# A change to a kernel

A Trainium2 kernel in Tile. Each change is traced through the code before it is run; then its result is given, and at the end why.

## The inputs

From the reference program:

~~~python
D_MODEL = 1024
BATCH = 1
SEQ = 2048
DEPTH = 1
MEM_LEN = 256
HEAD_DIM = 64
CHUNK = 128
A_GROUPS = 4
A_WIDTH = D_MODEL // 2
A_GROUP_W = A_WIDTH // A_GROUPS
SWA_HEADS = 4
SWA_KV_HEADS = 2
SWA_WIDTH = SWA_HEADS * HEAD_DIM
SWA_KV_WIDTH = SWA_KV_HEADS * HEAD_DIM
WINDOW = 128
MEM_HEADS = 4
MEM_WIDTH = MEM_HEADS * HEAD_DIM
MIX_WIDTH = A_WIDTH + SWA_WIDTH + MEM_WIDTH
IN_WIDTH = 2 * A_WIDTH + SWA_WIDTH + 2 * SWA_KV_WIDTH + MEM_WIDTH + MIX_WIDTH
N_BUCKETS = 32
MAX_DISTANCE = 128
EPS = 1e-6
NEG = -1e30
MIX_WIDTH_2 = D_MODEL
MLSTM_WIDTH = D_MODEL // 2
MLSTM_HEADS = 4
MLSTM_HEAD_DIM = MLSTM_WIDTH // MLSTM_HEADS
CHUNK_2 = 64
CONV_WIDTH = 4
POOL_WIDTH = MIX_WIDTH_2 - MLSTM_WIDTH
POOL_WINDOWS = (2, 4, 8, 16)
POOL_GROUP = POOL_WIDTH // len(POOL_WINDOWS)
N_IN = 4 * MLSTM_WIDTH + 2 * MLSTM_HEADS + POOL_WIDTH
XATTN_HEADS = 4
XATTN_HEAD_DIM = D_MODEL // XATTN_HEADS
N_EXPERTS = 16
N_GROUPS = 4
EXPERTS_PER_GROUP = N_EXPERTS // N_GROUPS
TOP_K = 2
def setup_inputs(seed=0):
    out = dict(first_inputs(seed))
    for name, value in second_inputs(seed + 1).items():
        if name != "x":
            out[name + "_2"] = value
    return out
def setup_inputs(seed=0):
    import zlib
    import numpy as np
    out = dict(_drawn_inputs(seed))
    spreads = {}
    factors = {'mem_norm_g': 7.748,
     'v_norm_g': 9.734,
     'v_norm_b': 26.083,
     'attn_sinks': 49.182,
     'b_i_2': 64.0,
     'head_norm_g_2': 6.259,
     'pool_scale_2': 2.85,
     'router_bias_2': 3.036,
     'ln_moe_b_2': 2.853,
     'b_spatial': 3.306,
     'rel_bias': 4.768}
    for name, (base, spread) in spreads.items():
        noise = np.random.default_rng([zlib.crc32(name.encode()), seed]).standard_normal(out[name].shape)
        drawn = base * np.exp(spread * noise) if base else spread * noise
        out[name] = __import__('jax').numpy.asarray(drawn.astype(out[name].dtype))
    for name, factor in factors.items():
        out[name] = (out[name] * factor).astype(out[name].dtype)
    return out
~~~

## The kernel

This version passes the check below. Parts that the changes do not touch are left out, as marked.

~~~python
import math
from contextlib import ExitStack
import numpy as np
import concourse.bass as bass
from concourse.bass import ds
import concourse.tile as tile
from concourse import mybir
from concourse._compat import with_exitstack
from concourse.masks import make_identity
F32 = mybir.dt.float32
F32R = mybir.dt.float32r
BF16 = mybir.dt.bfloat16
I32 = mybir.dt.int32
AF = mybir.ActivationFunctionType
OP = mybir.AluOpType
AX = mybir.AxisListType
D = 1024
S = 2048
T = 512
NSB = S // T
NI = T // 128
NTILE = S // 128
EPS = 1e-6
LN_EPS = 1e-5
ALPHA = 2.0 ** 0.25
C0 = math.sqrt(2.0 / math.pi)
C1 = C0 * 0.044715
BIGNEG = -1e30
MLS = 128 ** -0.5
HL_KB, LONG_KB, SHORT_KB = 40, 40, 20
MR_KB = 28
POOL_FIRST = 1
MANUAL = "Activation", "DVE"
ORDER = tuple(range(16))
FINAL = 15,
BLOCKS = 2, 2, 2, 2, 3, 2, 2, 3, 2, 2, 3, 3, 3, 3, 3, 2
def f32(ap):
    return ap.bitcast(F32)
def bcast_rows(ap, n, p=128):
    return bass.AP(tensor=ap.tensor, offset=ap.offset, ap=[[0, p], [1, n]])
@with_exitstack
def model(ctx, tc, A, out, taps=None, nsb=NSB, upto=9):
    nc = tc.nc
    taps = taps or {}
    PE, ACT, DVE, POOL, SP = nc.tensor, nc.scalar, nc.vector, nc.gpsimd, nc.sync
    const = ctx.enter_context(tc.tile_pool(name="const", bufs=1))
    dram = ctx.enter_context(tc.tile_pool(name="dram", bufs=1, space=bass.MemoryType.DRAM))
    ps = ctx.enter_context(tc.tile_pool(name="ps", bufs=1, space=bass.MemoryType.PSUM))
    def view(t, shape):
        n = int(np.prod(shape[1:]))
        t = t[:shape[0], 0:n]
        if len(shape) > 2:
            names = "abcd"[:len(shape) - 1]
            t = t.rearrange(f"p ({' '.join(names)}) -> p {' '.join(names)}",
                            **{c: v for c, v in zip(names[:-1], shape[1:])})
        return t
    def ring(name, kb, mem=None):
        size = int(kb * 256)
        if mem is None:
            mem = const.tile([128, size], F32, name=name)
        at = [0]
        def take(shape=None):
            if shape is None:
                at[0] = 0
                return None
            n = int(np.prod(shape[1:]))
            o = at[0] if at[0] + n <= size else 0
            at[0] = o + n
            return view(mem[:, o:o + n], shape)
        return take
    def rotate(tiles):
        n = [0]
        def take(shape):
            n[0] += 1
            return view(tiles[(n[0] - 1) % len(tiles)], shape)
        return take
    def partition(mem, *kbs):
        ends = [sum(kbs[:j + 1]) for j in range(len(kbs))]
        return [ring("", kb, mem[:, int((e - kb) * 256):int(e * 256)]) for kb, e in zip(kbs, ends)]
    rounded = const.tile([128, (64 + HL_KB) * 256], F32R, name="rounded")
    BIGH, BIGL, HL = partition(rounded, 32, 32, HL_KB)
    work = const.tile([128, (20 + SHORT_KB + LONG_KB) * 256], F32, name="work")
    RAW, XIN, XR, SHORT, LT = partition(work, 8, 8, 4, SHORT_KB, LONG_KB)
    banks = [ps.tile([128, 512], F32, name=f"bank{j}") for j in range(8)]
    turns = {"acc": rotate(banks[0:3]), "tr": rotate(banks[3:5]), "at": rotate(banks[5:8])}
    junk = const.tile([128, D], BF16, name="junk")
    def acc(n=512):
        return turns["acc"]((128, n))
    def trb():
        return turns["tr"]((128, 512))
    def atb(shape=(128, 512)):
        return turns["at"](shape)
    def T4(shape=(128, 1024)):
        return SHORT(shape)
    def T2(shape=(128, 512)):
        return SHORT(shape)
    def bigpair():
        return BIGH((128, 8, T)), BIGL((128, 8, T))
    def wpair(w):
        return HL((128, w)), HL((128, w))
    raws = [LT]
    def rawload(src, w):
        raw = raws[-1]((128, w))
        SP.dma_start(raw, src)
        return raw
    small = {}
    def sml(shape, name, dt=F32, bufs=3):
        key = (name, tuple(shape))
        if key not in small:
            small[key] = rotate([const.tile([shape[0], int(np.prod(shape[1:]))], dt, name=f"{name}{j}")
                                 for j in range(bufs)])
        return small[key](shape)
    def xin(src):
        t = XIN((128, D))
        SP.dma_start(t, src)
        return t
    ident = const.tile([128, 128], F32, name="ident")
    make_identity(nc, ident)
    ones = const.tile([128, 128], F32, name="ones")
    DVE.memset(ones, 1.0)
    mhalf = const.tile([128, 4], F32, name="mhalf")
    DVE.memset(mhalf, -0.5)
    def cload(name, shape, src=None):
        t = const.tile(list(shape), F32, name="c_" + name)
        SP.dma_start(t, A[name] if src is None else src)
        return t
    def rowload(name, n=D):
        t = LT((128, n))
        SP.dma_start(t, bcast_rows(A[name], n))
        return t
    def split(hi, lo, src, lo_eng=None, hi_eng=None):
        if hi_eng is DVE:
            DVE.tensor_copy(hi, src)
        else:
            ACT.copy(hi, src)
        return (lo_eng or DVE).tensor_sub(lo, src, f32(hi))
    def wload(src, w, lo_eng=None, into=None):
        raw = rawload(src, w)
        hi, lo = into or wpair(w)
        split(hi, lo, raw, lo_eng)
        return hi, lo
    def mm(o, l, r, start, stop):
        PE.matmul(o, l, r, start=start, stop=stop)
    def mm3(o, lh, ll, rh, rl, start, stop):
        mm(o, lh, rh, start, False)
        mm(o, lh, rl, False, False)
        mm(o, ll, rh, False, stop)
    def rstd_pow(src, eps, name, scale=1.0, n=1, bufs=3, then=None):
        v = sml([128, n], name + "v")
        POOL.tensor_scalar(v, src, scale, eps, op0=OP.mult, op1=OP.add)
        r = sml([128, n], name, bufs=bufs)
        d = POOL.tensor_tensor(r, v, mhalf[:, :n], op=OP.pow)
        if then:
            then(d)
        return r
    pending = []
    def defer(fn):
        pending.append(fn)
    def step():
        for fn in [pending.pop(0) for _ in range(len(pending))]:
            fn()
    def fm_group(chunks, ms, xh, xl, use, n=T, before=None, into=None):
        for m in (range(ms) if isinstance(ms, int) else ms):
            hi, lo = wload(chunks[m], 1024, into=into)
            if before:
                before(m)
            a = acc(n)
            for k in range(8):
                sl = slice(k * 128, (k + 1) * 128)
                mm3(a, hi[:, sl], lo[:, sl], xh[:, k, 0:n], xl[:, k, 0:n], k == 0, k == 7)
            step()
            use(m, a)
    def tm_group(chunks, W, xh, xl, use, before=None):
        ws = [wload(chunks[kc], 2 * W) for kc in range(4)]
        for t in range(NI):
# ... lines 176 to 198 left out
    wxa = dram.tile([2, 4, 128, 1024], F32, name="wxa")
    wvw = dram.tile([2, 4, 128, 1024], F32, name="wvw")
# ... lines 201 to 248 left out
    POOL.tensor_scalar(vgc, vgc, 0.25, 0.0, op0=OP.mult, op1=OP.add)
    b1d = dram.tile([3, 128, 1024], F32, name="b1d")
    wspT = T2((128, 4, 128))
    SP.dma_start(wspT, A["w_spT"])
    POOL.affine_select(wspT, wspT, pattern=[[0, 4], [1, 128]], compare_op=OP.is_ge, fill=0.0,
                       base=0, channel_multiplier=-1)
    BR = T2((128, 4, 128))
# ... lines 256 to 261 left out
    DVE.tensor_scalar(BR, BR, 0.25, None, op0=OP.mult)
# ... lines 263 to 266 left out
    POOL.affine_select(bias, bias, pattern=[[0, 4], [-1, 256]], compare_op=OP.is_ge, fill=BIGNEG,
                       base=128, channel_multiplier=1)
    POOL.affine_select(bias, bias, pattern=[[0, 4], [1, 256]], compare_op=OP.is_ge, fill=BIGNEG,
                       base=-1, channel_multiplier=-1)
    SP.dma_start(b1d[1], bias.rearrange("p a b -> p (a b)"))
    sink = const.tile([128, 4], F32, name="sink")
    SP.dma_start(sink, bcast_rows(A["sinks"], 4))
    nsink = const.tile([128, 4], F32, name="nsink")
    DVE.tensor_scalar(nsink, sink, -1.0, None, op0=OP.mult)
    sks = const.tile([128, 2 * (128 + T)], F32, name="sks")
# ... lines 277 to 281 left out
    def rms_rows(src):
        ssq = sml([128, 1], "ssq")
        ACT.activation(junk, src, AF.Square, accum_out=ssq)
        r = rstd_pow(ssq, EPS, "rrms", scale=1.0 / D)
        ACT.activation(src, src, AF.Copy, scale=r)
        return src
# ... lines 288 to 306 left out
    if x1d is None:
        x1d = dram.tile([S, D], F32, name="x1d")
    def gelu2(a):
        s = T2()
        ACT.activation(s, a, AF.Square)
        POOL.tensor_scalar(s, s, C1, C0, op0=OP.mult, op1=OP.add)
        DVE.tensor_tensor(s, s, a, op=OP.mult)
        ACT.activation(s, s, AF.Tanh)
        DVE.scalar_tensor_tensor(s, s, 1.0, a, op0=OP.add, op1=OP.mult)
        return s
    def silu2(a, dst=None):
        s = T2()
        ACT.activation(s, a, AF.Tanh, scale=0.5)
        if dst is None:
            dst = s
        DVE.scalar_tensor_tensor(dst, s, 1.0, a, op0=OP.add, op1=OP.mult)
        return dst
    def normed(sb):
# ... lines 325 to 338 left out
        R = T2()
# ... lines 340 to 348 left out
    def block1(sb, hh, hl, fill=None):
# ... lines 350 to 361 left out
        def use_qkv(m, a):
            if m < 2:
                ACT.copy(sqT[:, m, :], a)
            elif m == 2:
                ACT.copy(skT[:, 128:128 + T], a)
            else:
                svT = T2()
                ACT.copy(svT, a)
                p = trb()
                for i in range(NI):
                    PE.transpose(p[:, i * 128:(i + 1) * 128], svT[:, i * 128:(i + 1) * 128], ident)
                ACT.copy(svt[:, 1:, :], p.rearrange("p (a b) -> p a b", a=NI))
# ... lines 374 to 378 left out
        def attention(i):
# ... lines 380 to 382 left out
            L = T4((128, 4, 256))
# ... lines 384 to 406 left out
            def pv(P, h0, vs):
                PT = T4((128, 8, 128))
# ... lines 409 to 420 left out
            P = T4((128, 4, 256))
# ... lines 422 to 436 left out
            def values():
                pv(L, 0, lambda h, j: svt[:, i + j, (h // 2) * 64:(h // 2) * 64 + 64])
                pv(P, 4, lambda h, j: mvt[:, j, h * 64:h * 64 + 64])
                defer(gated)
            def gated():
                yf = yt.rearrange("p a b -> p (a b)")
                p = trb()
                for q in range(4):
                    PE.transpose(p[:, q * 128:(q + 1) * 128], yf[:, q * 128:(q + 1) * 128], ident)
                y = T2((128, 4, 128))
                DVE.tensor_tensor(y, p.rearrange("p (a b) -> p a b", a=4), zz[:, :, ts], op=OP.mult)
                split(yh[:, 4:8, ts], yl[:, 4:8, ts], y, POOL)
            defer(values)
        def at_step(where):
            return lambda j: [attention(i) for i, w in where.items() if w == j]
        def use_av(i, a):
# ... lines 453 to 460 left out
            for q in range(4):
                DVE.tensor_scalar(vn[:, q * 128:(q + 1) * 128], g[:, q * 128:(q + 1) * 128],
                                  mv[:, q, 0:1], rs[:, q:q + 1], op0=OP.subtract, op1=OP.mult)
            def mixed():
                sp = atb((128, 4, 128))
                for q in range(4):
                    mm(sp[:, q, :], vn[:, q * 128:(q + 1) * 128], wspT[:, q, :], True, True)
                for q in range(4):
                    DVE.scalar_tensor_tensor(ya[:, q, i * 128:(i + 1) * 128], sp[:, q, :], vgc[:, q:q + 1],
                                             BR[:, q, :], op0=OP.mult, op1=OP.add)
# ... lines 471 to 473 left out
        def use_au(m, a):
            g = gelu2(a)
            POOL.tensor_tensor(ya[:, m, :], ya[:, m, :], g, op=OP.mult)
        def use_za(m, a):
            g = silu2(a)
            POOL.tensor_tensor(g, g, ya[:, m, :], op=OP.mult)
            split(yh[:, m, :], yl[:, m, :], g, DVE)
# ... lines 481 to 512 left out
    cmask = const.tile([128, 128], F32, name="cmask")
    DVE.memset(cmask, 0.0)
    POOL.affine_select(cmask, cmask, pattern=[[1, 128]], compare_op=OP.is_ge, fill=-BIGNEG,
                       base=0, channel_multiplier=-1)
    halo = const.tile([128, 8, 3], F32, name="halo")
    DVE.memset(halo, 0.0)
    uhalo = const.tile([128, 4, 15], F32, name="uhalo")
    DVE.memset(uhalo, 0.0)
    Cst = const.tile([128, 4, 130], F32, name="Cst")
    DVE.memset(Cst, 0.0)
    mcar = const.tile([128, 4, 5], F32, name="mcar")
    DVE.memset(mcar, 0.0)
    rcp = const.tile([128, 4, 16], F32, name="rcp")
    POOL.iota(rcp, pattern=[[0, 4], [1, 16]], base=1, channel_multiplier=0, allow_small_or_imprecise_dtypes=True)
# ... lines 527 to 529 left out
    wmp = dram.tile([2, 4, 128, 1024], F32, name="wmp")
# ... lines 531 to 554 left out
    if x2d is None:
        x2d = dram.tile([S, D], F32, name="x2d")
    XW = D + 16
    x3d = dram.tile([S + 256, XW], F32, name="x3d")
    sumd = dram.tile([S + 384, D], F32, name="sumd")
# ... lines 560 to 591 left out
    def mixer(sb, xh, xl):
# ... lines 593 to 598 left out
        def use_v(j, i, a):
            ACT.copy(v1[i][:, 2 * j:2 * j + 2, 0:128], a[:, 0:256].rearrange("p (a b) -> p a b", a=2))
            if j == 0:
                DVE.tensor_copy(gtm[:, :, :, i], a[:, 256:264].rearrange("p (a b) -> p a b", a=2))
        def use_o(i, a):
            og[i] = LT((128, 512))
            ACT.activation(og[i], a, AF.Tanh, scale=0.5)
            POOL.tensor_scalar(og[i], og[i], 0.5, 0.5, op0=OP.mult, op1=OP.add)
# ... lines 607 to 618 left out
        DVE.scalar_tensor_tensor(ls, fg, 0.0, ls, op0=OP.min, op1=OP.subtract)
# ... lines 620 to 649 left out
        def use_qk(dst, c, m, a):
            z = T2((128, 3 + T))
            DVE.tensor_copy(z[:, 0:3], halo[:, c, :])
            ACT.copy(z[:, 3:], a)
            DVE.tensor_copy(halo[:, c, :], z[:, T:T + 3])
            s = T2()
            ACT.activation(s, a, AF.Copy, scale=conv[:, 3, c:c + 1])
            for k in range(3):
                DVE.scalar_tensor_tensor(s, z[:, k:k + T], conv[:, k, c:c + 1], s, op0=OP.mult, op1=OP.add)
            t = T2()
            ACT.activation(t, s, AF.Tanh, scale=0.5)
            DVE.scalar_tensor_tensor(dst[:, m, :], t, 1.0, s, op0=OP.add, op1=OP.mult)
# ... lines 662 to 697 left out
            def heads():
                p = trb()
                for h in range(4):
                    PE.transpose(p[:, h * 128:(h + 1) * 128], hold[0][:, h, :], ident)
                split(mh[:, 0:4, ts], ml[:, 0:4, ts], p.rearrange("p (a b) -> p a b", a=4))
# ... lines 703 to 764 left out
        def pool(t):
            if not upair:
                upair.append(wpair(1024))
            fm_group(A["w_u"], [NI - t], xh, xl, use_u, into=upair[0])
        tm_group(A["w_o"], 512, xh, xl, lambda i, a: (use_o(i, a), chunk(i)), lambda t: t and pool(t))
        pool(NI)
        x2h, x2l = bigpair()
        def done(i, x2):
            SP.dma_start(x2d[t0 + i * 128:t0 + (i + 1) * 128, :], x2)
            defer(lambda: to_T(x2, x2h, x2l, slice(i * 128, (i + 1) * 128)))
        residual_ln(wmp, mh, ml, x1d, t0, "lnm_g", "lnm_b", done)
        return x2h, x2l
    def cross(sb, x2h, x2l):
        t0 = sb * T
        ph, pl = bigpair()
        def use_sc(G, i, a):
# ... lines 781 to 785 left out
            P = T2((128, 2, 256))
# ... lines 787 to 794 left out
            def turned():
                p = trb()
                Pf = P.rearrange("p a b -> p (a b)")
                for q in range(4):
                    PE.transpose(p[:, q * 128:(q + 1) * 128], Pf[:, q * 128:(q + 1) * 128], ident)
                ks = slice(4 * G, 4 * G + 4)
                split(ph[:, ks, ts], pl[:, ks, ts], p.rearrange("p (a b) -> p a b", a=4))
            defer(turned)
        for G in range(2):
            tm_group(wxa[G], 512, x2h, x2l, lambda i, a: use_sc(G, i, a))
        def done(i, x3):
            rows = slice(t0 + i * 128, t0 + (i + 1) * 128)
            SP.dma_start(x3d[rows, 0:D], x3)
            if "x3" in taps:
                SP.dma_start(taps["x3"][rows, :], x3)
            if upto >= 3:
                defer(lambda: route(sb, i, x3))
            xa = T4()
            ACT.activation(xa, x3, AF.Copy, scale=ALPHA)
            SP.dma_start(sumd[rows, :], xa)
        nxt = normed(sb + 1) if sb + 1 < nsb else None
        residual_ln(wvw, ph, pl, x2d, t0, "lnx_g", "lnx_b", done)
        step()
        return nxt
    NMAX = 28
    NL = 4
    NFIN = 3, 5, 5, 3
    if upto >= 3:
        rw = cload("router_w", [128, 8, 16])
        rbias = const.tile([128, 16], F32, name="rbias")
        SP.dma_start(rbias, bcast_rows(A["router_b"], 16))
        descg = const.tile([128, 4], F32, name="descg")
        POOL.iota(descg, pattern=[[-1, 4]], base=4, channel_multiplier=0, allow_small_or_imprecise_dtypes=True)
        desce = const.tile([128, 16], F32, name="desce")
        POOL.iota(desce, pattern=[[-1, 16]], base=16, channel_multiplier=0, allow_small_or_imprecise_dtypes=True)
        e16 = const.tile([128, 16], F32, name="e16")
        POOL.iota(e16, pattern=[[16, 16]], base=0, channel_multiplier=0, allow_small_or_imprecise_dtypes=True)
        jthr = const.tile([128, 15], F32, name="jthr")
        POOL.iota(jthr, pattern=[[128, 15]], base=128, channel_multiplier=0, allow_small_or_imprecise_dtypes=True)
        iot = const.tile([128, 256], F32, name="iot")
        POOL.iota(iot, pattern=[[1, 256]], base=0, channel_multiplier=0, allow_small_or_imprecise_dtypes=True)
        tokid = const.tile([128, NTILE], F32, name="tokid")
        POOL.iota(tokid, pattern=[[128, NTILE]], base=-S, channel_multiplier=1, allow_small_or_imprecise_dtypes=True)
        tri = const.tile([128, 128], BF16, name="tri")
        DVE.memset(tri, 1.0)
        POOL.affine_select(tri, tri, pattern=[[1, 128]], compare_op=OP.is_gt, fill=0.0, base=0, channel_multiplier=-1)
        oneb = const.tile([128, 128], BF16, name="oneb")
        DVE.memset(oneb, 1.0)
        cum = const.tile([128, 16], F32, name="cum")
        DVE.memset(cum, 0.0)
        ogs = const.tile([128, NTILE, NL], BF16, name="ogs")
        tab = const.tile([128, 256], F32, name="tab")
        POOL.iota(tab, pattern=[[0, 256]], base=S, channel_multiplier=1, allow_small_or_imprecise_dtypes=True)
        second = tab.rearrange("p (e r) -> p e r", e=16)[:, :, 1]
        DVE.tensor_scalar(second, second, 128.0, None, op0=OP.add)
        tabi = const.tile([128, 256], I32, name="tabi")
# ... lines 851 to 864 left out
    def route_all(sb):
# ... lines 866 to 869 left out
        DVE.tensor_scalar(sc, sc, 1.0, None, op0=OP.add)
# ... lines 871 to 880 left out
        def first_max(v, desc, n, nm, into=None):
            sh = [128, NI, n]
            m = sml([128, NI], nm + "m", bufs=1)
            DVE.tensor_reduce(m, v, axis=AX.X, op=OP.max)
            k = T2(sh)
            DVE.tensor_tensor(k, v, m[:, :, None].to_broadcast(sh), op=OP.is_equal)
            DVE.tensor_tensor(k, k, desc[:, None, :].to_broadcast(sh), op=OP.mult)
            DVE.tensor_reduce(m, k, axis=AX.X, op=OP.max)
            into = k if into is None else into
            DVE.tensor_tensor(into, k, m[:, :, None].to_broadcast(sh), op=OP.is_equal)
            return into
# ... lines 892 to 915 left out
        DVE.tensor_reduce(sg, tmp, axis=AX.X, op=OP.add)
# ... lines 917 to 931 left out
        DVE.tensor_reduce(r2, tmp, axis=AX.X, op=OP.add)
# ... lines 933 to 935 left out
        DVE.tensor_reduce(hi, tmp, axis=AX.X, op=OP.add)
# ... lines 937 to 940 left out
        DVE.tensor_reduce(rb, cm, axis=AX.X, op=OP.add)
# ... lines 942 to 944 left out
        DVE.tensor_tensor(hi, hi, rb, op=OP.add)
        DVE.tensor_scalar(rb, rb, 1.0, -128.0, op0=OP.is_equal, op1=OP.mult)
        DVE.tensor_tensor(val, val, rb, op=OP.add)
        p = atb((128, 256))
        for i in range(NI):
            for k in range(2):
# ... lines 951 to 953 left out
                DVE.tensor_scalar(oi, iot, hi[:, k, i:i + 1], val[:, k, i:i + 1], op0=OP.is_equal, op1=OP.mult)
                mm(p, ol, oi, i == 0 and k == 0, i == NI - 1 and k == 1)
        DVE.tensor_tensor(tab, tab, p, op=OP.add)
    def moe():
        tabd = dram.tile([128, 256], I32, name="tabd")
        DVE.tensor_copy(tabi, tab)
        MRAW, MT, XG, YT, GAINS, FX = partition(work, MR_KB, 7.75, 16.25, 8, 8, 40 - MR_KB)
        raws.append(MRAW)
        any_ = rotate(banks)
        turns.update(acc=any_, at=any_, tr=any_)
        GU, DW, EH, TH = partition(rounded, 56, 24, 16, HL_KB - 32)
        FX = rotate([FX((128, D)) for _ in range(3)] + [sks[:, 0:D]])
        gains = GAINS((128, 2, D))
        for j, nm in enumerate(("lne_g", "lne_b")):
            SP.dma_start(gains[:, j], bcast_rows(A[nm], D))
        adds, reads, outs = [], [], []
        def apart(a, b):
            tc.declare_no_dep(a.ins, b.ins, reason="other tokens")
        def after(a, b):
            tc.add_manual_dep(a.ins, b.ins.name, mybir.DependencyInfo(mybir.DependencyClass.Sync,
                                                                      mybir.DependencyReason.DATA), reason="same tokens")
        line = [[], []]
        def queued(*ds_):
            if line[0]:
                for d in ds_:
                    for o in line[1]:
                        tc.add_manual_dep(d.ins, o.ins.name, mybir.DependencyInfo(
                            mybir.DependencyClass.NoSync, mybir.DependencyReason.DATA), reason="order")
            line[1] = ds_
            return ds_[0]
        class Unit:
            def __init__(self, load, src_gu, src_d, gate, n, lo=DVE, of=None, final=False):
                self.lo = lo
                self.final = final
                self.of = of
                self.load, self.src_gu, self.src_d, self.gate, self.n = load, src_gu, src_d, gate, n
                self.t, self.a, self.own = [], {}, []
                self.gu, self.dw = (of.gu, of.dw) if of else ([], [])
            def gather(self):
                self.idx = self.load()
                self.xg, self.at = [], []
                for ix in self.idx:
                    xg = XG((128, XW))
                    at = bass.IndirectOffsetOnAxis(ap=ix, axis=0)
                    queued(POOL.indirect_dma_start(out=xg, out_offset=None, in_=x3d[:, :], in_offset=at))
                    self.xg.append(xg)
                    self.at.append(at)
            def weights_up(self, kcs):
                for kc in () if self.of else kcs:
                    raw = rawload(self.src_gu(kc), 1024).rearrange("p (a b) -> p a b", a=2)
                    h, l = GU((128, 2, 512)), GU((128, 2, 512))
                    split(h, l, raw, self.lo)
                    self.gu += [(h[:, j], l[:, j]) for j in range(2)]
            def weights_down(self, f):
                if self.of:
                    return
                raw = rawload(self.src_d(f), 1024)
                h, l = DW((128, 1024)), DW((128, 1024))
                split(h, l, raw, self.lo)
                self.dw.append((h, l))
            def transposed(self):
                w = 128 * self.n
                self.eh, self.el = EH((128, 8, w)), EH((128, 8, w))
                for r, xg in enumerate(self.xg):
                    to_T(xg, self.eh, self.el, slice(r * 128, (r + 1) * 128))
                self.gc = [self.gate(xg[:, D:]) for xg in self.xg]
# ... lines 1020 to 1034 left out
            def act(self, f):
                if f == 0:
                    self.th, self.tl = TH((128, 2, 128 * self.n)), TH((128, 2, 128 * self.n))
                g, u = self.a[f][:, 0], self.a[f][:, 1]
                t = MT((128, 128 * self.n))
                ACT.activation(t, g, AF.Tanh, scale=0.5)
                DVE.scalar_tensor_tensor(t, t, 1.0, g, op0=OP.add, op1=OP.mult)
                DVE.tensor_tensor(t, t, u, op=OP.mult)
                if self.n == 2:
                    split(self.th[:, f, :], self.tl[:, f, :], t, DVE)
                else:
                    self.t.append(t)
            def turn(self):
                if self.n == 1:
                    for f in range(2):
                        p = trb()[:, 0:128]
                        PE.transpose(p, self.t[f], ident)
                        split(self.th[:, f], self.tl[:, f], p)
            def sums(self, mem):
                self.z = [fetch(at, mem)[0] for at in self.at]
                self.own = reads[-self.n:]
            def block(self, r, y):
                rs = slice(r * 128, (r + 1) * 128)
                for hf in range(2):
                    hs = slice(hf * 512, (hf + 1) * 512)
                    a = acc()
                    for f in range(2):
                        h, l = self.dw[f]
                        mm3(a, self.th[:, f, rs], self.tl[:, f, rs], h[:, hs], l[:, hs], f == 0, f == 1)
                    if self.final:
                        DVE.scalar_tensor_tensor(y[:, hs], a, self.gc[r], y[:, hs], op0=OP.mult, op1=OP.add)
                    else:
                        ACT.activation(y[:, hs], a, AF.Copy, scale=self.gc[r])
            def down(self):
                new = []
                for r in range(self.n):
                    y = self.z[r] if self.final else YT((128, D))
                    self.block(r, y)
                    if self.final:
                        measured.append((y, self.at[r], *stats(y, DVE), True, YT))
                    else:
                        new.append(self.store(y, self.at[r], new))
                if new:
                    queued(*new)
                    adds[:] = new
            def store(self, y, at, new):
                d = POOL.indirect_dma_start(out=sumd[:, :], out_offset=at, in_=y, in_offset=None,
                                            compute_op=OP.bypass if self.final else OP.add)
                for o in new:
                    apart(d, o)
                for o in adds:
                    after(d, o)
                for o in reads:
                    (apart if line[0] and o not in self.own else after)(d, o)
                return d
            def stored(self):
                new = []
                for y, at in zip(self.z, self.at):
                    new.append(self.store(y, at, new))
                queued(*new)
                adds[:] = new
        def run(units, early=None, mids={}, turn={}, late={}, hooks={}):
            n = len(units)
            for j in range(min(2, n)):
                units[j].gather()
            units[0].weights_up(range(4))
            units[0].transposed()
            if early:
                early()
            if n > 1:
                units[1].weights_up(range(3))
            for i, u in enumerate(units):
                v = units[i + 1] if i + 1 < n else None
                w = units[i + 2] if i + 2 < n else None
                if w:
                    w.gather()
                u.up(0)
                if i:
                    units[i - 1].weights_down(1)
                u.weights_down(0)
                u.act(0)
                if i:
                    units[i - 1].turn()
                if not v:
                    if i:
                        units[i - 1].down()
                    u.weights_down(1)
                if i in mids:
                    mids[i]()
                u.up(1)
                u.act(1)
                if v:
                    v.transposed()
                    v.weights_up([3])
                    if i in turn:
                        turn[i]()
                    if i:
                        units[i - 1].down()
                    if i in late:
                        late[i]()
                    if w:
                        w.weights_up(range(3))
                    for hook in hooks.get(i, ()):
                        hook()
                elif i in late:
                    late[i]()
                else:
                    u.turn()
                    u.down()
        def owners(cnt, n, first, shift, nm):
            ovb = sml([128, n], nm + "b", bufs=1)
            m = 16 - min(first)
            tmp, thr = MT((128, n, m)), MT((128, n, m))
            one = len(set(first)) == 1
            for j in range(1 if one else n):
                o, sh = (thr, [128, n, m]) if one else (thr[:, j:j + 1], [128, 1, m])
# ... lines 1151 to 1155 left out
            BJ = [128, NMAX, n]
# ... lines 1157 to 1173 left out
        ownd = dram.tile([128, NMAX], I32, name="ownd")
        ov = {}
        def overflow_table():
            POOL.dma_start(tabd, tabi)
            ov["own"], ov["n"] = owners(cum, 16, BLOCKS, 0, "ov")
            POOL.dma_start(ownd, ov["own"][:, 0])
        def static(e, r0, n, of=None):
            def gate(g):
                r = sml([128, 1], "gr", bufs=6)
                DVE.tensor_copy(r, g[:, e:e + 1])
                return r
            return Unit(lambda: [tabi[:, e * 16 + r:e * 16 + r + 1] for r in range(r0, r0 + n)],
                        lambda kc: A["w_gu"][e, kc], lambda f: A["w_dn"][e, f], gate, n,
                        POOL if e < POOL_FIRST else DVE, of, e in FINAL)
        def overflow(j):
            v = {}
            def load():
                js = slice(j, j + 1) if isinstance(j, int) else ds(j, 1)
                v["e"] = SP.value_load(ov["own"][0:1, 0, js], min_val=0, max_val=15)
                cv = SP.value_load(ov["own"][0:1, 1, js], min_val=0, max_val=255)
                ix = sml([128, 1], "ix", I32, bufs=5)
                SP.dma_start(ix, tabd[:, ds(cv, 1)])
                eo = sml([128, 1], "eo", I32)
                SP.dma_start(eo, ownd[:, ds(j, 1)])
                v["f"] = sml([128, 1], "ef", bufs=5)
                DVE.tensor_copy(v["f"], eo)
                return [ix]
            def gate(g):
                o = sml([128, 16], "go")
                DVE.scalar_tensor_tensor(o, iot[:, 0:16], v["f"], g, op0=OP.is_equal, op1=OP.mult)
                r = sml([128, 1], "gr", bufs=6)
                DVE.tensor_reduce(r, o, axis=AX.X, op=OP.add)
                return r
            return Unit(load, lambda kc: A["w_gu"][ds(v["e"], 1), kc].rearrange("e p n -> (e p) n"),
                        lambda f: A["w_dn"][ds(v["e"], 1), f].rearrange("e p n -> (e p) n"), gate, 1)
        tabg = tab[:, 0:NL * 16]
        tabgi = tab[:, 80:80 + NL * 16].bitcast(I32)
        gr2, ghi, gval = (tab[:, 160 + 16 * j:176 + 16 * j] for j in range(3))
        tabgd = dram.tile([128, NL * 16], I32, name="tabgd")
        def group_ranks():
# ... lines 1214 to 1231 left out
            BJ = [128, NTILE, 15]
# ... lines 1233 to 1240 left out
        def group_owners():
            ov["gown"], ov["gn"] = owners(ov["cnt"], NL, NFIN, 0, "og")
            nit = MT((128, 1))
            DVE.tensor_tensor(nit, ov["n"], ov["gn"], op=OP.max)
            ov["nit"] = sml([128, 1], "nit", I32, bufs=1)
            DVE.tensor_copy(ov["nit"], nit)
        placing = []
        def place(ts):
            if placing:
                p = atb((128, NL * 16))
                for j, (ol, oi) in enumerate(placing):
                    mm(p, ol, oi, j == 0, j == len(placing) - 1)
                placing.clear()
                DVE.tensor_tensor(tabg, tabg, p, op=OP.add)
            for t in ts:
                ol, oi = MT((128, 128)), MT((128, NL * 16))
                DVE.tensor_scalar(ol, iot[:, 0:128], gr2[:, t:t + 1], None, op0=OP.is_equal)
                DVE.tensor_scalar(oi, iot[:, 0:NL * 16], ghi[:, t:t + 1], gval[:, t:t + 1], op0=OP.is_equal, op1=OP.mult)
                placing.append((ol, oi))
        def placed():
            place([])
            DVE.tensor_copy(tabgi, tabg)
            POOL.dma_start(tabgd, tabgi)
        def fetch(at, mem, done=None):
            x = mem((128, D))
            d = POOL.indirect_dma_start(out=x, out_offset=None, in_=sumd[:, :], in_offset=at)
            for o in done or adds:
                after(d, o)
            for o in adds:
                if done and o not in done:
                    apart(d, o)
            reads.append(queued(d))
            return x, at
        def stats(x, on):
            mv = sml([128, 2], "fmv", bufs=6)
            if on is ACT:
                ACT.activation(junk, x, AF.Copy, scale=-1.0 / D, accum_out=mv[:, 0:1])
                ACT.activation(junk, x, AF.Square, bias=mv[:, 0:1], accum_out=mv[:, 1:2])
            else:
                st = sml([128, 2, 6], "fst", bufs=2)
                for hf in range(2):
                    DVE.bn_stats(st[:, hf, :], x[:, hf * 512:(hf + 1) * 512])
                DVE.bn_aggr(mv, st)
            r = rstd_pow(mv[:, 1:2], LN_EPS, "fr", scale=1.0 / D if on is ACT else 1.0, bufs=6, then=queued)
            return mv[:, 0:1], OP.add if on is ACT else OP.subtract, r
        def scaled(z, at, mean, op, r, static=True, mem=None):
            x = mem((128, D)) if mem else z
            DVE.scalar_tensor_tensor(x, z, mean, gains[:, 0], op0=op, op1=OP.mult)
            DVE.scalar_tensor_tensor(x, x, r, gains[:, 1], op0=OP.mult, op1=OP.add)
            d = POOL.indirect_dma_start(out=out[:, :], out_offset=at, in_=x, in_offset=None,
                                        bounds_check=S - 1, oob_is_err=False)
            for o in outs:
                (apart if static else after)(d, o)
            outs.append(d)
            if static:
                queued(d)
        def finish(tiles, ons=(DVE,), static=True):
            for (x, at), s in zip(tiles, [stats(x, on) for (x, at), on in zip(tiles, ons)]):
                scaled(x, at, *s, static=static)
        ready, got, measured = [], [], []
        def group_done(g):
            for c in range(NFIN[g]):
                ready.append((bass.IndirectOffsetOnAxis(ap=tabgi[:, g * 16 + c:g * 16 + c + 1], axis=0), tuple(adds)))
        def measure():
            while got:
                x, at = got.pop(0)
                measured.append((x, at, *stats(x, DVE)))
        def fetches(n, mem=FX):
            for _ in range(min(n, len(ready))):
                at, done = ready.pop(0)
                got.append(fetch(at, mem, done))
        def norms(left=0):
            while len(measured) > left:
                scaled(*measured.pop(0))
        units, mids, turn, late, hooks, owns = [], {}, {}, {}, {}, []
        for e in ORDER:
            units.append(static(e, 0, 2))
            if BLOCKS[e] == 3:
                units.append(static(e, 2, 1, units[-1]))
            owns += [e] * (len(units) - len(owns))
        N = len(units)
        for g in range(4):
            j = max(j for j, e in enumerate(owns) if e // 4 == g and e not in FINAL)
            if j < N - 2:
                hooks[j + 1] = [lambda g=g: group_done(g)]
        def fetched(j):
            if units[j].final:
                units[j].sums(FX)
            if j == N - 2:
                fetches(len(ready), XG)
            elif not units[j].final:
                fetches(1 if len(ready) < 3 and not units[j + 1].final else 2)
        def before(j):
            k = len(measured)
            measure()
            if j > 1 and units[j - 2].final:
                norms(len(measured) - k)
                units[j - 2].stored()
        for j in range(5, N - 1):
            mids[j], turn[j], late[j] = lambda j=j: before(j), lambda j=j: fetched(j), norms
            if units[j - 1].final:
                late[j] = lambda: norms(2)
        tables = [group_ranks, *(lambda j=j: place(range(4 * j, 4 * j + 4)) for j in range(4)), placed]
        for j, fn in enumerate(tables):
            mids[j] = fn
        assert len(tables) == 6
        hooks.setdefault(5, []).append(overflow_table)
        hooks.setdefault(7, []).append(group_owners)
        def last():
            measure()
            units[N - 1].sums(MRAW)
            group_done(3)
            fetches(NFIN[3], XG)
            norms()
        def end():
            u, mixed = units[N - 1], []
            for r in range(u.n):
                u.block(r, u.z[r])
                measured.append((u.z[r], u.at[r], *stats(u.z[r], DVE), True, MRAW))
            for on in (ACT, DVE, ACT):
                x, at = got.pop(0)
                mixed.append((x, at, *stats(x, on)))
            norms(1)
            u.stored()
            norms()
            for f in mixed:
                scaled(*f)
        mids[N - 1], late[N - 1] = last, end
        with tc.manual_schedule(engines={getattr(mybir.EngineType, e) for e in MANUAL}):
            line[0] = True
            run(units, None, mids, turn, late, hooks)
            line[0] = False
        assert not ready and not got
        nit = nc.values_load(ov["nit"][0:1, 0:1], min_val=0, max_val=NMAX)
        with tc.For_i(0, nit) as j:
            u = overflow(j)
            run([u])
            finish([fetch(u.at[0], FX)], static=False)
            cv = SP.value_load(ov["gown"][0:1, 1, ds(j, 1)], min_val=0, max_val=NL * 16 - 1)
            ix = sml([128, 1], "ix", I32, bufs=5)
            SP.dma_start(ix, tabgd[:, ds(cv, 1)])
            finish([fetch(bass.IndirectOffsetOnAxis(ap=ix, axis=0), FX)], static=False)
    hT = normed(0)
    list(memory_side)
# ... lines 1385 to 1395 left out
def chunked(w, kk=2):
    k, n = w.shape
    return np.ascontiguousarray(
        w.reshape(k // (128 * kk), kk, 128, n).transpose(0, 2, 1, 3).reshape(k // (128 * kk), 128, kk * n))
def fmchunk(w):
    k, n = w.shape
    return np.ascontiguousarray(
        w.reshape(k // 128, 128, n // 128, 128).transpose(2, 1, 0, 3).reshape(n // 128, 128, k))
def buckets():
    nb, md = 32, 128
    dist = np.arange(128)[:, None] + 128 - np.arange(256)[None, :]
    n = np.maximum(dist, 0)
    me = nb // 2
    large = me + (np.log(np.maximum(n, 1) / me) / np.log(md / me) * (nb - me)).astype(np.int32)
    large = np.minimum(large, nb - 1)
    return np.where(n < me, n, large).astype(np.int32)
def cols(v):
    return np.ascontiguousarray(v.reshape(-1, 128).T)
# ... lines 1414 to 1457 left out
def kernel(**inputs):
    import concourse.bacc as bacc
    from concourse.bass_utils import run_bass_kernel_spmd
    arrays = prep(inputs)
    nc = bacc.Bacc("TRN2", target_bir_lowering=False, num_devices=1)
    aps = {k: nc.dram_tensor(f"in_{k}", v.shape, mybir.dt.from_np(v.dtype), kind="ExternalInput").ap()
           for k, v in arrays.items()}
    out = nc.dram_tensor("out_0_dram", (S, D), F32, kind="ExternalOutput").ap()
    with tile.TileContext(nc) as tc:
        model(tc, aps, out)
    r = run_bass_kernel_spmd(nc, [{f"in_{k}": v for k, v in arrays.items()}], core_ids=[0])
    return np.asarray(r.results[0]["out_0_dram"]).reshape(1, S, D)
~~~

## The check

Each version is built for the chip and then run in the instruction-level simulator with its race detector on. The run must end, and the outputs must be finite and agree with the reference within bounds. A version can fail by a data race, a semaphore race, a deadlock, NaN or inf, wrong values, a read of memory that it has not written, or a refusal by the build. The simulator fills memory that was never written with NaN and refuses most reads of bytes that still belong to an earlier tile. Tile gives a tile its slot at its first write; tiles of one tag take their slots in the order in which the code first writes them, while other ready work may be reordered; a deadlock over slots is found when the kernel is built.

## Change 1, to the kernel above

~~~diff
--- before.py
+++ after.py
@@ -31,8 +31,8 @@
 MR_KB = 28
 POOL_FIRST = 1
 MANUAL = "Activation", "DVE"
-ORDER = tuple(range(16))
-FINAL = 15,
+ORDER = 0, 1, 2, 3, 4, 5, 6, 7, 9, 10, 11, 12, 13, 14, 8, 15
+FINAL = 8, 15
 BLOCKS = 2, 2, 2, 2, 3, 2, 2, 3, 2, 2, 3, 3, 3, 3, 3, 2
 def f32(ap):
     return ap.bitcast(F32)
@@ -818,7 +818,7 @@
         return nxt
     NMAX = 28
     NL = 4
-    NFIN = 3, 5, 5, 3
+    NFIN = 3, 5, 3, 3
     if upto >= 3:
         rw = cload("router_w", [128, 8, 16])
         rbias = const.tile([128, 16], F32, name="rbias")
@@ -966,7 +966,13 @@
         gains = GAINS((128, 2, D))
         for j, nm in enumerate(("lne_g", "lne_b")):
             SP.dma_start(gains[:, j], bcast_rows(A[nm], D))
-        adds, reads, outs = [], [], []
+        adds, reads, outs = {}, [], []
+        def behind(d, g=None, done=None):
+            for h, l in adds.items():
+                for o in l:
+                    (apart if done and o not in done or g not in (None, h) else after)(d, o)
+            for o in done or ():
+                after(d, o)
         def apart(a, b):
             tc.declare_no_dep(a.ins, b.ins, reason="other tokens")
         def after(a, b):
@@ -982,8 +988,8 @@
             line[1] = ds_
             return ds_[0]
         class Unit:
-            def __init__(self, load, src_gu, src_d, gate, n, lo=DVE, of=None, final=False):
-                self.lo = lo
+            def __init__(self, load, src_gu, src_d, gate, n, lo=DVE, of=None, final=False, g=None):
+                self.lo, self.g, self.ymem, self.soon = lo, g, YT, False
                 self.final = final
                 self.of = of
                 self.load, self.src_gu, self.src_d, self.gate, self.n = load, src_gu, src_d, gate, n
@@ -1051,7 +1057,7 @@
                         PE.transpose(p, self.t[f], ident)
                         split(self.th[:, f], self.tl[:, f], p)
             def sums(self, mem):
-                self.z = [fetch(at, mem)[0] for at in self.at]
+                self.z = [fetch(at, mem, self.g)[0] for at in self.at]
                 self.own = reads[-self.n:]
             def block(self, r, y):
                 rs = slice(r * 128, (r + 1) * 128)
@@ -1068,22 +1074,21 @@
             def down(self):
                 new = []
                 for r in range(self.n):
-                    y = self.z[r] if self.final else YT((128, D))
+                    y = self.z[r] if self.final else self.ymem((128, D))
                     self.block(r, y)
                     if self.final:
-                        measured.append((y, self.at[r], *stats(y, DVE), True, YT))
+                        measured.append((y, self.at[r], *stats(y, ACT), True, YT))
                     else:
                         new.append(self.store(y, self.at[r], new))
                 if new:
                     queued(*new)
-                    adds[:] = new
+                    adds[self.g] = new
             def store(self, y, at, new):
                 d = POOL.indirect_dma_start(out=sumd[:, :], out_offset=at, in_=y, in_offset=None,
                                             compute_op=OP.bypass if self.final else OP.add)
                 for o in new:
                     apart(d, o)
-                for o in adds:
-                    after(d, o)
+                behind(d, self.g)
                 for o in reads:
                     (apart if line[0] and o not in self.own else after)(d, o)
                 return d
@@ -1092,7 +1097,7 @@
                 for y, at in zip(self.z, self.at):
                     new.append(self.store(y, at, new))
                 queued(*new)
-                adds[:] = new
+                adds[self.g] = new
         def run(units, early=None, mids={}, turn={}, late={}, hooks={}):
             n = len(units)
             for j in range(min(2, n)):
@@ -1115,9 +1120,9 @@
                 u.act(0)
                 if i:
                     units[i - 1].turn()
+                if i and (u.soon or not v):
+                    units[i - 1].down()
                 if not v:
-                    if i:
-                        units[i - 1].down()
                     u.weights_down(1)
                 if i in mids:
                     mids[i]()
@@ -1128,7 +1133,7 @@
                     v.weights_up([3])
                     if i in turn:
                         turn[i]()
-                    if i:
+                    if i and not u.soon:
                         units[i - 1].down()
                     if i in late:
                         late[i]()
@@ -1184,7 +1189,7 @@
                 return r
             return Unit(lambda: [tabi[:, e * 16 + r:e * 16 + r + 1] for r in range(r0, r0 + n)],
                         lambda kc: A["w_gu"][e, kc], lambda f: A["w_dn"][e, f], gate, n,
-                        POOL if e < POOL_FIRST else DVE, of, e in FINAL)
+                        POOL if e < POOL_FIRST else DVE, of, e in FINAL, e // 4)
         def overflow(j):
             v = {}
             def load():
@@ -1261,14 +1266,10 @@
             place([])
             DVE.tensor_copy(tabgi, tabg)
             POOL.dma_start(tabgd, tabgi)
-        def fetch(at, mem, done=None):
+        def fetch(at, mem, g=None, done=None):
             x = mem((128, D))
             d = POOL.indirect_dma_start(out=x, out_offset=None, in_=sumd[:, :], in_offset=at)
-            for o in done or adds:
-                after(d, o)
-            for o in adds:
-                if done and o not in done:
-                    apart(d, o)
+            behind(d, g, done)
             reads.append(queued(d))
             return x, at
         def stats(x, on):
@@ -1300,15 +1301,14 @@
         ready, got, measured = [], [], []
         def group_done(g):
             for c in range(NFIN[g]):
-                ready.append((bass.IndirectOffsetOnAxis(ap=tabgi[:, g * 16 + c:g * 16 + c + 1], axis=0), tuple(adds)))
+                ready.append((bass.IndirectOffsetOnAxis(ap=tabgi[:, g * 16 + c:g * 16 + c + 1], axis=0), g, tuple(adds[g])))
         def measure():
             while got:
                 x, at = got.pop(0)
                 measured.append((x, at, *stats(x, DVE)))
         def fetches(n, mem=FX):
             for _ in range(min(n, len(ready))):
-                at, done = ready.pop(0)
-                got.append(fetch(at, mem, done))
+                got.append(fetch(*ready[0][:1], mem, *ready.pop(0)[1:]))
         def norms(left=0):
             while len(measured) > left:
                 scaled(*measured.pop(0))
@@ -1319,27 +1319,20 @@
                 units.append(static(e, 2, 1, units[-1]))
             owns += [e] * (len(units) - len(owns))
         N = len(units)
-        for g in range(4):
+        for g in range(3):
             j = max(j for j, e in enumerate(owns) if e // 4 == g and e not in FINAL)
-            if j < N - 2:
-                hooks[j + 1] = [lambda g=g: group_done(g)]
-        def fetched(j):
-            if units[j].final:
-                units[j].sums(FX)
-            if j == N - 2:
-                fetches(len(ready), XG)
-            elif not units[j].final:
-                fetches(1 if len(ready) < 3 and not units[j + 1].final else 2)
-        def before(j):
-            k = len(measured)
-            measure()
-            if j > 1 and units[j - 2].final:
-                norms(len(measured) - k)
-                units[j - 2].stored()
-        for j in range(5, N - 1):
-            mids[j], turn[j], late[j] = lambda j=j: before(j), lambda j=j: fetched(j), norms
-            if units[j - 1].final:
-                late[j] = lambda: norms(2)
+            hooks[j + 1] = [lambda g=g: group_done(g)]
+        for j in range(5, N - 2):
+            mids[j], turn[j], late[j] = measure, lambda: fetches(1), norms
+        units[N - 2].soon, units[N - 3].ymem = True, XG
+        def last_but_one():
+            assert not ready and not got and not measured
+            group_done(3)
+            units[N - 2].sums(FX)
+        def rest():
+            units[N - 1].sums(FX)
+            fetches(NFIN[3], XG)
+        mids[N - 2], turn[N - 2] = last_but_one, rest
         tables = [group_ranks, *(lambda j=j: place(range(4 * j, 4 * j + 4)) for j in range(4)), placed]
         for j, fn in enumerate(tables):
             mids[j] = fn
@@ -1347,24 +1340,21 @@
         hooks.setdefault(5, []).append(overflow_table)
         hooks.setdefault(7, []).append(group_owners)
         def last():
-            measure()
-            units[N - 1].sums(MRAW)
-            group_done(3)
-            fetches(NFIN[3], XG)
+            u = units[N - 2]
+            mixed.extend((x, at, *stats(x, ACT)) for x, at in got)
+            got.clear()
             norms()
+            u.stored()
         def end():
-            u, mixed = units[N - 1], []
+            u = units[N - 1]
+            scaled(*mixed.pop(0))
             for r in range(u.n):
                 u.block(r, u.z[r])
                 measured.append((u.z[r], u.at[r], *stats(u.z[r], DVE), True, MRAW))
-            for on in (ACT, DVE, ACT):
-                x, at = got.pop(0)
-                mixed.append((x, at, *stats(x, on)))
-            norms(1)
+                scaled(*mixed.pop(0))
             u.stored()
             norms()
-            for f in mixed:
-                scaled(*f)
+        mixed = []
         mids[N - 1], late[N - 1] = last, end
         with tc.manual_schedule(engines={getattr(mybir.EngineType, e) for e in MANUAL}):
             line[0] = True
~~~

### Trace

1. Hunks in order.
 - `ORDER` moves expert 8 to just before 15, and `FINAL = 8, 15`.
 - `NFIN` for group 2 goes from 5 to 3.
 - `adds` becomes a dict per group. `behind` orders within a group and calls `apart` across groups.
 - `Unit` gains `g`, `ymem`, `soon`.
 - `sums`, `down`, `store`, `stored` use the group. In `down`, a final unit's stats move to ACT.
 - `run` calls `units[i-1].down()` early when `u.soon`.
 - `static` passes `e // 4`; `fetch` takes `g`; `group_done` and `fetches` carry it.
 - The schedule tail is rewritten: `last_but_one`, `rest`, `last`, `end`. Memory touched: `sumd` rows and the rings XG, FX, YT, MRAW.

2. Unit list. `BLOCKS` gives 3 for experts 4, 7, 10, 11, 12, 13, 14, so N = 23. Units 0-3 are e0-e3; 4, 5 are e4; 6 is e5; 7 is e6; 8, 9 are e7; 10 is e9; 11, 12 are e10; 13, 14 are e11; 15-20 are e12, e13, e14 in pairs; 21 is e8; 22 is e15. Hooks fall at 4, 10 and 15, each after the `down` of its group's last non-final unit.

3. Do the asserts hold? Fetches run at `turn[5..20]`, one each. Group 0's three run at 5-7, group 1's five at 11-15, group 2's three at 16-18. The last is measured at 19 and normalised at `late[19]`. At `mids[21]` all three lists are empty. `adds[3]` then holds unit 20's store, because `units[21].soon` puts that `down` ahead of `mids`. Closed.

4. XG. It has `int(16.25*256)` = 4160 elements, four slots of 1040. There are 39 gathers in all (9·2 + 7·3), so the pointer is at 3120 when unit 20 takes (128, 1024): it gets 3120..4144. That slot held gather 35, unit 21's first block, already transposed at i = 20 with its gate copied by `DVE.tensor_copy(r, g[:, e:e + 1])`. The next take wraps: 0, 1024, 2048, over gathers 36-38. `rest` runs after `v.transposed()` for unit 22, so these are dead too. Ends at 3072, clear of 3120. Closed.

5. FX, small tiles and MRAW. Eleven fetches leave FX at slot 3; unit 21 gets 3 and 0, unit 22 gets 1 and 2. `fmv` and `fr` have six buffers. Five are live in `last`; two are consumed by `norms()` before unit 22 adds two, so none is overwritten early. MRAW's raw loads end before `end` takes it. Closed.

6. Deadlock? `queued` follows code order on Pool. The ACT stats in `last` need fetches issued in `rest`, which wait for unit 20's store, issued earlier. Each wait points backwards. Closed.

7. Are the `apart` pairs of `behind` truly disjoint? Real tokens belong to one group, but padding does not. `tab` starts as `base=S, channel_multiplier=1`, and column 1 of every expert gets `second + 128`. Unfilled slots therefore address row S+p, or S+128+p in a second block, the same rows for every expert. Column 1's offset separates the two stores that `for o in new: apart(d, o)` leaves unordered. Stores of different groups now rely on something else.

8. Boundary group 0 to 1. Units 3 and 4 both use YT slots 0, 1 (8 KB is two tiles). Unit 4's write of each waits for unit 3's store to finish reading it, so equal padding rows are ordered. Boundary 1 to 2: unit 9 used YT slot 1 and unit 10's first block uses slot 0, so the ring does not help. However `turn[11]` fetches with `done` = unit 9's store, a Sync edge on Pool, before `units[10].down()`. Boundary 2 to 3: `turn[16]` does the same for unit 14. These close.

9. The tail. Unit 21's `sums` is `apart` from unit 20's store. Unit 20 is a third block, padding S+p; e8's first block would have to be underfull (fewer than 128 tokens) to read that. The counts are not printed, so this one is only possible.

10. Unit 21 against unit 22. Both have two blocks; their second blocks pad to S+128+p. `rest` issues `units[N - 1].sums(FX)`, reading those rows. `last` then runs `u.stored()` for unit 21, a bypass write of the same rows. In `store`, `for o in reads` gives `apart` because that read is not in `self.own`. The first consumer of unit 22's z is `u.block` in `end`, after the store. The intervening waits concern the three XG fetches, separate DMAs. The Trainium skill's DMA page says two DMAs through one engine or queue are not ordered; only the full completion semaphore is.

11. The final stores. `end` calls `u.stored()` for unit 22 with g = 3; `behind` finds unit 21's stores under `adds[2]` and calls `apart`. Both write S+128+p with bypass. Does anything wait for unit 21's stores? FX slots 3 and 0 are not reused before then. The mixed outputs write `out`, and MRAW is separate. The `queued` edges are NoSync: issue order only. No printed line waits for the first write to land.

12. Does padding exist there? Two blocks hold 256 slots. Sixteen experts share 4096 assignments, a mean of 256, while `BLOCKS` provides 39·128 = 4992 slots. Experts 8 and 15 given two blocks are probably below 256, so both have empty slots at the high partitions. Exact counts cannot be formed; if either expert fills its second block, the conflict vanishes.

13. Remaining places. The overflow loop's unit has `g=None`, so `behind` uses `after` for every entry. How group tables exclude e8's tokens lies in the left-out part of `route_all`; no guess is made. ACT statistics reuse an existing path.

14. Weighing. Rings, asserts and queue order hold. The foremost fault is on `sumd` padding rows S+128+p: unit 21's store against unit 22's read, then against unit 22's store, declared apart with no wait between. It touches no output value, so it would appear as a race, conditional on both second blocks being partly empty. The forecast is a data race; a pass remains possible if the counts or an unseen order separate the rows.

Verdict before the run: it fails with a data race (chance of passing: 40 in 100).

### Result

The version failed with a data race.

~~~text
RaceCondition: Single-core race (core 0)
WRITE(sumd_867) without proper synchronization with prior op WRITE(sumd_867) that updates DMASW1_49 to 240, but this WRITE only waited on DMASW1_49 >= 224. Both are SDMA packets (numbered per (queue, engine) ring, over the whole run, in the order their producers registered them): prior is packet #113 on SWDGE queue 0 (qPoolDynamic) engine 8; current is packet #118 on SWDGE queue 0 (qPoolDynamic) engine 8: same ring (engine 8), but no packet from #113 up to (not including) #118 carries DMB or WB, and a bit on the later packet itself orders nothing before it. Remedy: DMB or WB on the earlier pac [cut]
Prior Instruction I-19681 :  PL DMACopy wait:S[DMASW1_49]>=224 out=[dt.float32@sumd_867_set:[[1024, 2432], [1, 1024]]] in=[dt.float32@work_64_set+17408:[[20480, 128], [1, 1024]], dt.int32@tabi_901_set+129:[[256, 128], [1, 1]], R[Pool_last_index_19679]] queue=qPoolDynamic mode=Copy oob_is_err=True cce_op=AluOpType.bypass single_packet=False ant_dge_precooked=False  update:S[DMASW1_49]+=16
Current Instruction I-19793 :  PL DMACopy wait:S[DMASW6_49]>=224 out=[dt.float32@sumd_867_set:[[1024, 2432], [1, 1024]]] in=[dt.float32@work_64_set+19456:[[20480, 128], [1, 1024]], dt.int32@tabi_901_set+241:[[256, 128], [1, 1]], R[Pool_last_index_19791]] queue=qPoolDynamic mode=Copy oob_is_err=True cce_op=AluOpType.bypass single_packet=False ant_dge_precooked=False  update:S[DMASW6_49]+=16
~~~

## Trying a fix

Step 11 found it: prior I-19681 stores through tabi+129 (expert 8, block two), current I-19793 through tabi+241 (expert 15), both writing `sumd` padding. Current needs DMASW1_49 at 240. The repair orders every store behind all groups' stores, covering step 8's boundaries; fetches stay group-local.

~~~diff
--- before.py
+++ after.py
@@ -1089,5 +1089,5 @@
                 for o in new:
                     apart(d, o)
-                behind(d, self.g)
+                behind(d)
                 for o in reads:
                     (apart if line[0] and o not in self.own else after)(d, o)
~~~

With `g` left at None, `behind` calls `after` for unit 21's stores too, so expert 15's writes wait for the full count. All those waits point at earlier Pool stores, so no cycle arises. Unit 22's read of the padding precedes unit 21's store, on the same partitions and likely the same rings. Remaining risks are the overflow loop and the values, which the race hid, and the left-out grouping of expert 8's tokens. These weigh less than the closed fault. Chance of passing: 86 in 100.

The patched version passed the check.

The patched version passed in the simulator and was not run on a chip. The real wait cures the race. Only expert 15's store lacked it. The other edges that `behind(d)` adds repeat an order that other waits already gave: step 8 found the earlier boundaries closed, and the fetches of `rest`, issued before unit 21's stores, wait for unit 20's store. Fetches stay group-local. The rest of change 1 was tested only as a whole.

## Why change 1 failed

The deciding rule, in the message, is that neither a shared ring nor issue order orders two writes; the DMA page agrees and asks for the completion semaphore. Before the change one `adds` list with `for o in adds: after(d, o)` gave the last store that wait. On a chip the writes are equally unordered, but rows from S up hold no token and `bounds_check=S - 1` drops them from `out`, so the output is likely unharmed (not run).

The trace in hindsight. Step 10 applies to a read followed by a write the rule that leaves two writes unordered, and step 14 counts that pair into the fault. Step 11 decided it, with steps 7 and 12 giving the shared rows. Step 5's slots recount: 11 FX fetches leave slots 3, 0 and then 1, 2, and the message's offsets 17408 and 19456 are slots 0 and 2.

Step 12's underfull blocks were a guess that the reported overlap likely confirms. Step 10's read by unit 22 before unit 21's store, the first half of step 14's fault, remains `apart` in the patched version and was not reported. The runs do not bear that half out: within one ring a later write comes after an earlier read, which likely covers it. Step 9's pair, unit 21's `sums` against unit 20's store, also stays `apart`, since the patch changes only `store`, and it was not reported. Step 13 left the group tables to lines that are not printed.

To carry over. When a change drops waits between scatters because their tokens are disjoint, check the rows that empty slots address too: padding shared by two groups still needs a completion wait between the writes.
